# A change to a kernel

A Trainium2 kernel in raw Bass. Each change is traced through the code before it is run; then its result is given, and at the end why.

## The inputs

From the reference program:

~~~python
D_MODEL = 1024
BATCH = 1
SEQ = 2048
DEPTH = 1
DEC_BATCH = 8
DEC_SEQ = 16
PAST_LEN = 4096
CHUNK = 64
HEAD_DIM = 64
SWA_HEADS = 8
SWA_KV_HEADS = 2
SWA_GROUP = SWA_HEADS // SWA_KV_HEADS
WINDOW = 128
WIN_CHUNKS = WINDOW // CHUNK
SWA_WIDTH = SWA_HEADS * HEAD_DIM
SWA_KV_WIDTH = SWA_KV_HEADS * HEAD_DIM
SB_HEADS = 8
SB_WIDTH = SB_HEADS * HEAD_DIM
SB_BLOCK = 128
MEM_TOKENS = 256
MEM_HEADS = 4
MEM_HEAD_DIM = 128
MEM_WIDTH = MEM_HEADS * MEM_HEAD_DIM
N_BRANCH = 3
ROPE_THETA = 10000.0
EPS = 1e-6
IN_SIZES = (SWA_WIDTH, SWA_KV_WIDTH, SWA_KV_WIDTH, SWA_WIDTH,
            SB_WIDTH, SB_WIDTH, SB_WIDTH, SB_WIDTH,
            MEM_WIDTH, MEM_WIDTH, N_BRANCH * D_MODEL)
IN_WIDTH = 2 * SWA_WIDTH + 2 * SWA_KV_WIDTH + 4 * SB_WIDTH + 2 * MEM_WIDTH + N_BRANCH * D_MODEL
kernel_name = 'hybrid_swa_sink_stickbreak_memxattn_step'
_drawn_inputs = setup_inputs
def setup_inputs(seed: int = 0) -> dict:
    key = jax.random.key(seed)
    ks = jax.random.split(key, 24)
    f32 = jnp.float32
    def nrm(k, shape, scale):
        return jax.random.normal(k, shape, f32) * scale
    swa_rows = min(WINDOW, PAST_LEN)
    return {
        'x_prompt': nrm(ks[0], (BATCH, SEQ, D_MODEL), 1.0),
        'x_sample': nrm(ks[1], (DEC_BATCH, DEC_SEQ, D_MODEL), 1.0),
        'mem_prompt': nrm(ks[2], (BATCH, MEM_TOKENS, D_MODEL), 1.0),
        'cache_swa_k': nrm(ks[3], (DEPTH, DEC_BATCH, swa_rows, SWA_KV_HEADS, HEAD_DIM), 1.0),
        'cache_swa_v': nrm(ks[4], (DEPTH, DEC_BATCH, swa_rows, SWA_KV_HEADS, HEAD_DIM), 1.0),
        'cache_sb_k': nrm(ks[5], (DEPTH, DEC_BATCH, PAST_LEN, SB_HEADS, HEAD_DIM), 1.0),
        'cache_sb_v': nrm(ks[6], (DEPTH, DEC_BATCH, PAST_LEN, SB_HEADS, HEAD_DIM), 1.0),
        'cache_mem_k': nrm(ks[7], (DEPTH, DEC_BATCH, MEM_TOKENS, MEM_HEADS, MEM_HEAD_DIM), 1.0),
        'cache_mem_v': nrm(ks[8], (DEPTH, DEC_BATCH, MEM_TOKENS, MEM_HEADS, MEM_HEAD_DIM), 1.0),
        'g_norm': 1.0 + nrm(ks[9], (DEPTH, D_MODEL), 0.02),
        'w_in': nrm(ks[10], (DEPTH, D_MODEL, IN_WIDTH), D_MODEL ** -0.5),
        'swa_sinks': nrm(ks[11], (DEPTH, SWA_HEADS), 0.5),
        'g_mem': 1.0 + nrm(ks[12], (DEPTH, D_MODEL), 0.02),
        'w_mem_kv': nrm(ks[13], (DEPTH, D_MODEL, 2 * MEM_WIDTH), D_MODEL ** -0.5),
        'w_br_a': nrm(ks[14], (DEPTH, SWA_WIDTH, D_MODEL), SWA_WIDTH ** -0.5),
        'w_br_b': nrm(ks[15], (DEPTH, SB_WIDTH, D_MODEL), SB_WIDTH ** -0.5),
        'w_br_c': nrm(ks[16], (DEPTH, MEM_WIDTH, D_MODEL), MEM_WIDTH ** -0.5),
        'w_out': nrm(ks[17], (DEPTH, D_MODEL, D_MODEL), D_MODEL ** -0.5),
        'g_final': 1.0 + nrm(ks[18], (D_MODEL,), 0.02),
    }
def setup_inputs(seed=0):
    import zlib
    import numpy as np
    out = dict(_drawn_inputs(seed))
    spreads = {}
    factors = {'g_norm': 2.819, 'swa_sinks': 64.0, 'g_mem': 2.9, 'g_final': 8.4}
    for name, (base, spread) in spreads.items():
        noise = np.random.default_rng([zlib.crc32(name.encode()), seed]).standard_normal(out[name].shape)
        drawn = base * np.exp(spread * noise) if base else spread * noise
        out[name] = __import__('jax').numpy.asarray(drawn.astype(out[name].dtype))
    for name, factor in factors.items():
        out[name] = (out[name] * factor).astype(out[name].dtype)
    return out
~~~

## The kernel

This version passes the check below. Parts that the changes do not touch are left out, as marked.

~~~python
import concourse.bass as bass
from concourse import mybir
from contextlib import ExitStack
F32 = mybir.dt.float32
F32R = mybir.dt.float32r
BF16 = mybir.dt.bfloat16
ACT = mybir.ActivationFunctionType
ALU = mybir.AluOpType
AX = mybir.AxisListType
P = 128
D = 1024
KC = D // P
SEQ = 2048
DB, DT = 8, 16
# ... lines 15 to 17 left out
MEM = 256
# ... lines 19 to 25 left out
QA, KA, VA, GA, QB, KB, VB, GB, QC, GC, GM = 0, 4, 5, 6, 10, 14, 18, 22, 26, 30, 34
GROUPS = [(0, 512), (512, 512), (1024, 512), (1536, 384), (1920, 256)]
class Bank:
    def __init__(self, nc, stack, tag):
        self.nc, self.stack, self.tag, self.sems = nc, stack, tag, []
# ... lines 31 to 33 left out
    def sb(self, name, shape, dtype=F32):
        return self.stack.enter_context(self.nc.sbuf_tensor(f"{self.tag}_{name}", shape, dtype))
    def ps(self, name, shape=(P, 512), dtype=F32):
        return self.stack.enter_context(self.nc.psum_tensor(f"{self.tag}_{name}", list(shape), dtype))
    def sem(self, name):
        self.sems.append(self.nc.alloc_semaphore(f"{self.tag}_{name}"))
        return self.sems[-1]
def f32(ap):
    return ap.bitcast(F32)
def wait(eng, sem, count):
    if not isinstance(count, int) or count > 0:
        eng.wait_ge(sem, count)
def phase_normalize(nc, block, d, hid, ident, w_raw, w_hi, w_lo):
    tiles = [("m", 0), ("m", 1)] + [("x", t) for t in range(NT + 1)]
    LAST = len(tiles) - 1
# ... lines 49 to 51 left out
    with ExitStack() as stack:
        m = Bank(nc, stack, "nrm")
        hid_m = [m.sb(f"hidden_mem_{n}", [P, KC, MEM], F32R) for n in ("hi", "lo")]
# ... lines 55 to 68 left out
        squared, rooted, inverted, scaled, turned, hi_done, lo_done = (m.sem(x) for x in (
            "squared", "rooted", "inverted", "scaled", "turned", "hi_done", "lo_done"))
        w_loaded = [m.sem(f"w_loaded{u}") for u in (0, 1)]
        w_hi_done, w_lo_done = m.sem("w_hi_done"), m.sem("w_lo_done")
# ... lines 73 to 217 left out
        return m, dict(turned=turned, scaled=scaled, lo_done=lo_done, w_lo_done=w_lo_done, kv_summed=kv_summed, kv_out=kv_out,
                       rows_copied=rows_copied, tiles=len(tiles), chunks=NMC)
# ... lines 220 to 226 stand in the diff
    Z, R, ZR, YC, TB = 4, 4, 3, 2, 3
# ... lines 228 to 234 left out
        c, (first, width) = chunks[n // G][0], GROUPS[n % G]
# ... lines 236 to 261 left out
        w_loaded = [m.sem(f"w_loaded{u}") for u in (0, 1)]
        w_hi_done, w_lo_done = m.sem("w_hi_done"), m.sem("w_lo_done")
        summed, emptied, turned, rows_copied = (m.sem(x) for x in ("summed", "emptied", "turned", "rows_copied"))
        cos_done, sin_done, rope_done = (m.sem(x) for x in ("cos_done", "sin_done", "rope_done"))
        z_stored = [m.sem(f"z_stored{s}") for s in range(Z)]
# ... lines 267 to 271 left out
        hid_stored = m.sem("hid_stored")
# ... lines 273 to 275 left out
            sp.wait_ge(nrm["turned"], nrm["tiles"])
# ... lines 277 to 336 left out
            act.wait_ge(nrm["turned"], nrm["tiles"])
# ... lines 338 to 467 left out
def phase_stick(nc, block, d, ident, hid_last, w_raw, w_hi, w_lo, places, prj, prj_bank):
# ... lines 469 to 473 left out
    N = len(units)
    def width(n):
        _, kind, a, b = units[n]
# ... lines 477 to 482 left out
    kblocks = [n for n in decodes if units[n][3] != NEW]
# ... lines 484 to 501 stand in the diff
    def shares():
# ... lines 503 to 518 left out
    share, rest_of_gates = shares()
    ends_in = {seg[0]: s for s, seg in enumerate(share) if seg and seg[2] == KC}
    ended_at = {s: p for p, s in ends_in.items()}
# ... lines 522 to 525 left out
    with ExitStack() as stack:
# ... lines 527 to 530 left out
        early, q_split = places[0:2], places[2:4]
        k_split = [early, [m.sb(f"k_{x}1", [P, SEQ], F32R) for x in ("hi", "lo")]]
# ... lines 533 to 540 left out
        a_t = [m.sb(f"a_t{i}", [P, 2, 512]) for i in (0, 1)]
# ... lines 542 to 546 left out
        od = m.sb("od", [P, P])
        g_out = m.sb("g_out", [P, 512])
# ... lines 549 to 552 left out
        mask_loaded, masks, zeroed, ones_set = (m.sem(x) for x in ("mask_loaded", "masks", "zeroed", "ones_set"))
        kq_loaded = [m.sem(f"kq_loaded{g}") for g in range(4)]
        v_loaded, early_loaded = m.sem("v_loaded"), m.sem("early_loaded")
        gate_loaded = [m.sem(f"gate_loaded{i}") for i in (0, 1)]
        u_stored = [m.sem(f"u_stored{i}") for i in (0, 1)]
# ... lines 558 to 562 left out
        z_done, sig_done, left_done, a_done = (m.sem(x) for x in ("z_done", "sig_done", "left_done", "a_done"))
        a_turned, a_copied = ([m.sem(f"{x}{i}") for i in (0, 1)] for x in ("a_turned", "a_copied"))
        o_added, o_taken, gated = (m.sem(x) for x in ("o_added", "o_taken", "gated"))
# ... lines 566 to 572 stand in the diff
            beta[n] = betas[x % 4]
        for x, n in enumerate(news):
            beta[n] = beta_new[x % 2]
        def beta_before(n):
            ring, size = (news, 2) if n in news else (wide, 4)
            x = ring.index(n) - size
# ... lines 579 to 588 stand in the diff
            return slice(first, first + w)
        @block.sync
        def _(sp):
# ... lines 592 to 615 left out
            def load_new(r, a):
# ... lines 617 to 619 left out
                else:
                    sp.wait_ge(zeroed, 2)
                for hp in (0, 1):
                    sp.dma_start(qd[a][HD * hp:HD * hp + HD, :, DT * hp:DT * hp + DT],
# ... lines 624 to 632 stand in the diff
                queries = f32(early[0][:, :]).rearrange("p (c n) -> p c n", c=8)
                for kv in (0, 1):
# ... lines 635 to 640 stand in the diff
# ... lines 641 to 645 left out
            for sem, count in prj["rows_stored"]:
                sp.wait_ge(sem, count)
# ... lines 648 to 654 stand in the diff
# ... lines 655 to 663 left out
# ... lines 664 to 669 stand in the diff
# ... lines 670 to 686 left out
        def _(pe):
            def gates(p, k0, k1):
                v, c, off, w = gpieces[p]
                x = GC_N * v + c
                if k0 == 0:
                    if x < 2:
                        pe.wait_ge(prj["w_lo_done"], prj["chunks"] - 1 + x)
                    wait(pe, w_lo_done, x - 1)
                    if p >= 1 and bank_before(p) >= 0:
                        pe.wait_ge(g_emptied, bank_before(p) + 1)
# ... lines 697 to 703 stand in the diff
                    last = pe.matmul(out, w_lo[x % 2][:, k, :], hi, start=False, stop=k == KC - 1)
                if k1 == KC:
                    last.then_inc(g_summed, 1)
# ... lines 707 to 807 left out
            for s in range(N + LAG_O):
# ... lines 809 to 814 left out
                if 0 <= s - LAG_T < N:
# ... lines 816 to 830 stand in the diff
                wait(act, w_loaded, 16 * (x - 2))
                act.wait_ge(g_summed, w_last[x - 2] + 1)
                act.activation(w_hi[x % 2][:, :, :], w_raw[:, :, :], ACT.Copy).then_inc(w_hi_done, 1)
            def after_piece(p):
# ... lines 835 to 846 stand in the diff
# ... lines 847 to 853 left out
            def copy_k(n):
# ... lines 855 to 859 left out
# ... lines 860 to 867 stand in the diff
                if s - 1 in ended_at:
                    after_piece(ended_at[s - 1])
                if s < N:
# ... lines 871 to 880 stand in the diff
            for a in (0, 1):
                dve.memset(qd[a][:, :, :], 0.0).then_inc(zeroed, 1)
# ... lines 883 to 935 left out
            def copy_k(n):
# ... lines 937 to 939 left out
                for c in (0, 2):
                    dve.wait_ge(kd_turned, 4 * i + c + 1)
# ... lines 942 to 947 stand in the diff
                    dve.wait_ge(a_turned[p], n + 1 if p == 0 else with_two(n))
                    dve.tensor_copy(a_t[n % 2][0:keys, p, 0:cols], turn_bank[0:keys, p, 0:cols]).then_inc(a_copied[p], 1)
            for s in range(N + LAG_O):
# ... lines 951 to 954 left out
                if 0 <= s - LAG_T < N:
# ... lines 956 to 972 stand in the diff
            def after_piece(p):
                store_gates(p)
                if p in w_last and w_last.index(p) + 2 < WN:
                    pool.wait_ge(g_summed, p + 1)
                    rest_w(w_last.index(p) + 2)
# ... lines 978 to 1004 left out
            for s in range(N + LAG_O + 1):
                if s - 1 in ended_at:
                    after_piece(ended_at[s - 1])
                if s < N:
# ... lines 1009 to 1023 stand in the diff
              35: ("on", 0, 0), 38: ("n", 1, 0), 44: ("on", 1, 0)}
# ... lines 1025 to 1027 left out
    N = len(units)
    at = {u: n for n, u in enumerate(units)}
    soft = [n for n in range(N) if units[n][0] in ("w", "m", "s", "n")]
# ... lines 1031 to 1038 left out
    zT, qk = d["zT"], d["qkT"]
# ... lines 1040 to 1043 left out
    with ExitStack() as stack:
        m = Bank(nc, stack, "att")
        wk, wv = m.sb("wk", [P, DB, P]), m.sb("wv", [P, DB, P])
# ... lines 1047 to 1065 stand in the diff
        top, neg_top, sink_gap, sink_exp, total, inverse = ([m.sb(f"{x}{i}", [P, 4]) for i in (0, 1)] for x in (
# ... lines 1067 to 1074 stand in the diff
        masks_loaded, sinks_loaded = m.sem("masks_loaded"), m.sem("sinks_loaded")
# ... lines 1076 to 1080 left out
        masks, negs, zeroed, wq_done = m.sem("masks"), m.sem("negs"), m.sem("zeroed"), m.sem("wq_done")
        k_hi_done, k_lo_done, q_hi_done, q_lo_done = (m.sem(x) for x in ("k_hi_done", "k_lo_done", "q_hi_done", "q_lo_done"))
        scored, topped, negated, gapped, exped = (m.sem(x) for x in ("scored", "topped", "negated", "gapped", "exped"))
        wholed, totaled, normed, turned, added = (m.sem(x) for x in ("wholed", "totaled", "normed", "turned", "added"))
        act_copied, dve_copied = m.sem("act_copied"), m.sem("dve_copied")
        taken = [m.sem(f"taken{i}") for i in (0, 1)]
        wk_loaded, wq_loaded, mq_loaded, sg_loaded, od_loaded = (m.sem(x) for x in (
            "wk_loaded", "wq_loaded", "mq_loaded", "sg_loaded", "od_loaded"))
# ... lines 1089 to 1094 stand in the diff
            elif n in by_dve:
                eng.wait_ge(dve_copied, upto(n, by_dve))
# ... lines 1097 to 1102 left out
        def _(sp):
# ... lines 1104 to 1109 stand in the diff
                    for hp in (0, 1):
# ... lines 1111 to 1128 left out
            def load_s_values(b):
                if b >= 4:
# ... lines 1131 to 1137 stand in the diff
            sp.dma_start(sinks[:, :], d["swa_sinks"][0, :].partition_broadcast(P)).then_inc(sinks_loaded, 16)
            sp.dma_start(f32(mk_lo[:, :, :]), d["mT"][0:4, :, :].rearrange("c p n -> p c n")).then_inc(mk_loaded, 16)
# ... lines 1140 to 1185 left out
        def _(pe):
# ... lines 1187 to 1308 left out
            for sem, count in stk["a_copied"]:
                pe.wait_ge(sem, count)
            pe.wait_ge(*stk["o_taken"])
# ... lines 1312 to 1317 stand in the diff
                    turn(s - LAG_T)
# ... lines 1319 to 1321 left out
        def _(act):
# ... lines 1323 to 1342 left out
            def copy_t(n):
# ... lines 1344 to 1350 left out
                else:
                    act.activation(prob_t[x % 2][:, :, :], t_bank[:, :, :], ACT.Copy).then_inc(act_copied, 1)
# ... lines 1353 to 1364 stand in the diff
                tok = slice(512 * x, 512 * x + 512)
# ... lines 1366 to 1449 left out
            dve.tensor_scalar(neg_sinks[:, :].rearrange("p (x v j) -> p x v j", x=2, v=2), sinks[:, :].rearrange("p (v x j) -> p x v j", x=2, v=2),
# ... lines 1451 to 1461 stand in the diff
                    leave(s - LAG_T)
# ... lines 1463 to 1468 left out
                if s == at["tw", 0, 0]:
                    dve.wait_ge(wq_loaded, 16 * 12)
                    dve.tensor_copy(wq_b[:, :, :, :], wq[:, :, :].rearrange("p h (b t) -> p b h t", t=DT)).then_inc(wq_done, 1)
                    dve.tensor_scalar(neg_sink[:, :], sink[:, :], -1.0, None, ALU.mult).then_inc(negs, 1)
# ... lines 1473 to 1478 stand in the diff
                part = (slice(None), slice(None), slice(T % 2 * P, T % 2 * P + P))
# ... lines 1480 to 1487 left out
            def store(p):
                tok = slice(256 * p, 256 * p + 256)
                for bank, last in ((0, ("w", 2 * p + 1, 1)), (1, ("m", 2 * p + 1, 0))):
                    pool.wait_ge(taken[bank], upto(at[last], ends[bank]))
# ... lines 1492 to 1497 stand in the diff
                    store(units[s - LAG_O - 1][1] // 2)
                if s in soft:
                    normalise(s)
            pool.wait_ge(taken[0], upto(at["s", 1, 0], ends[0]))
# ... lines 1502 to 1511 stand in the diff
    N, A = len(order), 4
    late = order.index(8)
    zT = d["zT"]
    gates = zT[GM:GM + 24, :, :].rearrange("(i c) p n -> c p i n", c=KC)
# ... lines 1516 to 1520 left out
    def count(g, c, i):
        return 24 * g + 3 * c + i + 1
    with ExitStack() as stack:
# ... lines 1524 to 1537 stand in the diff
        mean_sq, root, rstd = ([m.sb(f"{n}{i}", [P, 1]) for i in (0, 1)] for n in ("mean_sq", "root", "rstd"))
        bank = [[m.ps(f"y{s}{i}") for i in range(3)] for s in (0, 1)]
        f_bank = [[m.ps(f"f{i}") for i in (0, 1)], bank[0][0:2]]
        w_loaded = [m.sem(f"w_loaded{i}") for i in (0, 1)]
        w_hi_done, w_first_done, w_lo_done = (m.sem(n) for n in ("w_hi_done", "w_first_done", "w_lo_done"))
        u_loaded = [m.sem(f"u_loaded{i}") for i in range(3)]
        u_hi_done, u_lo_done = m.sem("u_hi_done"), m.sem("u_lo_done")
        g_loaded = [m.sem(f"g_loaded{i}") for i in (0, 1)]
        summed, gated, half_merged, merged_done = (m.sem(n) for n in ("summed", "gated", "half_merged", "merged_done"))
# ... lines 1547 to 1553 left out
# ... lines 1554 to 1559 stand in the diff
                cols = slice(c * P, c * P + P)
                if c == 2:
                    sp.wait_ge(w_first_done, 1)
                wait(sp, w_lo_done, c - 2)
                for kv in (0, 1):
                    sp.dma_start(w_raw[c % 2][HD * kv:HD * kv + HD, 0:4, :], w_a[kv, :, :, cols]).then_inc(w_loaded[c % 2], 16)
                sp.dma_start(w_raw[c % 2][:, 4:8, :], w_b[:, :, cols]).then_inc(w_loaded[c % 2], 16)
                sp.dma_start(w_raw[c % 2][:, 8:12, :], w_c[:, :, cols]).then_inc(w_loaded[c % 2], 16)
# ... lines 1568 to 1587 left out
            def load_u(g):
                first, width = GROUP[g]
                for i in range(3):
                    if g:
# ... lines 1592 to 1604 stand in the diff
# ... lines 1605 to 1628 left out
            for n in range(2, N):
                load_x(n)
                if n + A - 2 < N:
# ... lines 1632 to 1640 stand in the diff
                act.activation(w_out(w_hi, c), w_raw[c % 2][:, 0:KC, :], ACT.Copy).then_inc(wo_hi_done, 1)
# ... lines 1642 to 1644 left out
            def square(n):
# ... lines 1646 to 1649 left out
# ... lines 1650 to 1667 stand in the diff
# ... lines 1668 to 1674 left out
        @block.vector
        def _(dve):
            dve.memset(eps[:, :], EPS).then_inc(eps_set, 1)
            def weights(c):
                if c == 4:
                    for sem, n in att["all_stored"]:
                        dve.wait_ge(sem, n)
                dve.wait_ge(w_hi_done, c + 1)
                dve.tensor_tensor(w_lo[:, c, :, :], w_raw[c % 2][:, :, :], f32(w_hi[:, c, :, :]), ALU.subtract).then_inc(w_lo_done, 1)
# ... lines 1684 to 1689 left out
            def finish(n):
# ... lines 1691 to 1700 left out
# ... lines 1701 to 1717 stand in the diff
                    dve.wait_ge(g_loaded[s], 16 * (4 * g + c // 2) + 16)
                    for i in range(3):
                        dve.wait_ge(summed, count(g, c, i))
# ... lines 1721 to 1727 stand in the diff
            for n in range(1, A - 1):
                rest_a(n)
            for n in range(N):
                if n + A - 1 < N:
                    rest_a(n + A - 1)
# ... lines 1733 to 1740 stand in the diff
# ... lines 1741 to 1757 left out
        def _(pe):
# ... lines 1759 to 1780 left out
            for n in range(N):
# ... lines 1782 to 1786 left out
                for half in (0, 1):
                    blocks = slice(4 * half, 4 * half + 4)
                    out = f_bank[u][half][:, :]
                    for k in range(KC):
                        if n == 0 and half == 0:
                            pe.wait_ge(wo_lo_done, k + 1)
                        hi, lo = (w_out(w, k)[:, blocks, :] for w in (w_hi, w_lo))
                        pe.matmul(out, a_hi[slot][:, k, :], hi, start=k == 0, stop=False)
# ... lines 1795 to 1801 stand in the diff
    scratch("zT", [NCH, P, TOK])
# ... lines 1803 to 1810 left out
    with ExitStack() as top:
        block = top.enter_context(nc.Block())
        def hidden(stack, g, width):
            return [stack.enter_context(nc.sbuf_tensor(f"hidden{g}_{n}", [P, KC, width], F32R)) for n in ("hi", "lo")]
        def weights(stack, name, dtype=F32):
            return stack.enter_context(nc.sbuf_tensor(name, [P, KC, P], dtype))
        first = hidden(top, 0, 512)
        places = [h[:, 4 * i:4 * i + 4, :].rearrange("p k n -> p (k n)") for h in first for i in (0, 1)]
        ident = top.enter_context(nc.sbuf_tensor("ident", [P, P], F32))
        with ExitStack() as stack:
            last = hidden(stack, 3, TOK - 1536)
            w_raw = [weights(stack, "w_raw0")]
            w_hi, w_lo = ([weights(stack, f"w_{n}{u}", F32R) for u in (0, 1)] for n in ("hi", "lo"))
            with ExitStack() as front:
                hid = [first, hidden(front, 1, 512), hidden(front, 2, 512), last]
                w_raw.append(weights(front, "w_raw1"))
# ... lines 1827 to 1834 stand in the diff
# ... lines 1835 to 1845 left out
    window, chunk = np.zeros((P, 2, 2 * P)), np.zeros((P, P))
# ... lines 1847 to 1879 left out
~~~

## The check

Each version is built for the chip and then run in the instruction-level simulator with its race detector on. The run must end, and the outputs must be finite and agree with the reference within bounds. A version can fail by a data race, a semaphore race, a deadlock, NaN or inf, wrong values, a read of memory that it has not written, or a refusal by the build. The simulator fills memory that was never written with NaN and refuses most reads of bytes that still belong to an earlier tile.

## Change 1, to the kernel above

~~~diff
--- before.py
+++ after.py
@@ -220,7 +220,7 @@
 def phase_project(nc, block, d, hid, ident, w_raw, w_hi, w_lo, nrm, nrm_bank):
     chunks = ([(c, "rope") for c in range(QA, QA + 4)] + [(KA, "rope"), (VA, "rows")] + [(c, "split") for c in range(QB, QB + 4)]
               + [(c, "both") for c in range(KB, KB + 4)] + [(c, "rows") for c in range(VB, VB + 4)]
-              + [(c, "copy") for c in range(QC, QC + 4)] + [(c, "silu") for g in (GA, GB, GC) for c in range(g, g + 4)])
+              + [(c, "silu") for g in (GA, GB, GC) for c in range(g, g + 4)])
     N, G = len(chunks), len(GROUPS)
     pieces = [(i, g) for i in range(N) for g in range(G)]
     kind = [chunks[i][1] for i, _ in pieces]
@@ -484,18 +484,21 @@
     wide = [n for n in range(N) if n not in news]
     pieces = [1 if n in news else 2 for n in range(N)]
     last_prompt = [max(n for n in prompts if units[n][0] == r) for r in range(ROUNDS)]
+    FIRST = last_prompt[-1] + 2
+    last_piece = {}
     last_of_batch = {n: units[n][0:3:2] for n in decodes if units[n][3] == 0}
     last_of_tile = {n: units[n][0:3:2] for n in prompts if units[n][3] == 0}
     def with_two(n):
         return sum(p == 2 for p in pieces[:n + 1])
     def opens(n):
         return units[n][3] == (NEW if units[n][1] == "d" else units[n][2] // 4)
-    GC_N = 24
+    filler = list(range(GM, GM + 24)) + list(range(QC, QC + 4))
+    GC_N = len(filler)
     token_groups = [3, 0, 1, 2]
     parts = {3: [(0, 384), (384, 256)], 0: [(0, 512)], 1: [(0, 512)], 2: [(0, 512)]}
     gpieces = [(v, c, off, w) for v, g in enumerate(token_groups) for c in range(GC_N) for off, w in parts[g]]
     GN = len(gpieces)
-    LEAD, KEEP = 6, 2
+    LEAD, KEEP = 6, 1
     w_last = [max(p for p in range(GN) if gpieces[p][0:2] == (v, c)) for v in range(4) for c in range(GC_N)]
     WN = len(w_last)
     turn_over = [w_last[GC_N * v + GC_N - 1] for v in range(3)]
@@ -566,7 +569,8 @@
         od_stored = m.sem("od_stored")
         w_loaded, w_hi_done, w_lo_done = m.sem("w_loaded"), m.sem("w_hi_done"), m.sem("w_lo_done")
         g_summed, g_emptied, g_stored = m.sem("g_summed"), m.sem("g_emptied"), m.sem("g_stored")
-        slab_loaded = [m.sem(f"slab_loaded{k}") for k in range(KC)]
+        lead_stored = [m.sem(f"lead_stored{i}") for i in range(4)]
+        slab_loaded = [m.sem(f"slab_loaded{k}") for k in range(KC // 2)]
         first_hi_done, first_lo_done = [m.sem(f"first_{x}_hi_done") for x in "kq"], m.sem("first_lo_done")
         beta = [None] * N
         for x, n in enumerate(wide):
@@ -579,10 +583,17 @@
             return ring[x] if x >= 0 else None
         def bank_of(p):
             return (g_bank, o_bank, turn_bank[:, 0, :], turn_bank[:, 1, :])[p % 4 if p < LEAD else 0]
+        def out_of(p):
+            return a_t[p % 2][:, p // 2 % 2, :] if p < LEAD else g_out
         def bank_before(p):
             return p - 4 if p < LEAD else max(q for q in range(p) if q >= LEAD or q % 4 == 0)
         def first_tile(place):
             return place[:, :].rearrange("p (c n) -> p c n", c=8)[:, :, 0:P]
+        def leads_stored(eng):
+            for i in range(4):
+                eng.wait_ge(lead_stored[i], 16 * len(range(i, LEAD, 4)))
+        def piece_stored(eng, p):
+            eng.wait_ge(g_stored, 16 * (p - LEAD + 1))
         def tokens(p):
             v, _, off, w = gpieces[p]
             first = 512 * token_groups[v] + off
@@ -624,9 +635,15 @@
                                  d["zT"][QB:QB + 4, HD * hp:HD * hp + HD, first:first + DT].rearrange("c p n -> p c n")).then_inc(qd_loaded[a], 16)
                 sp.dma_start(kn[a][:, :, :], d["zT"][KB:KB + 4, :, first:first + DT].rearrange("c p n -> p c n")).then_inc(qd_loaded[a], 16)
             def load_w(x):
-                c = GM + x % GC_N
+                c = filler[x % GC_N]
                 wait(sp, w_lo_done, x - 2)
                 sp.dma_start(w_raw[:, :, :], w_in[:, :, c * P:c * P + P]).then_inc(w_loaded, 16)
+            def load_hidden(v):
+                sp.wait_ge(g_summed, turn_over[v - 1] + 1)
+                for k in range(0, KC, 2):
+                    for h in (0, 1):
+                        sp.dma_start(f32(hid_last[h][:, k:k + 2, 0:512]),
+                                     d["hid"][h, token_groups[v], k:k + 2, :, :].rearrange("k p n -> p k n")).then_inc(slab_loaded[k // 2], 16)
             def load_early():
                 sp.wait_ge(z_done, last_prompt[ROUNDS - 2] + 1)
                 sp.dma_start(f32(early[1][:, :]), d["qkT"][4, :, 0:SEQ]).then_inc(early_loaded, 16)
@@ -635,6 +652,8 @@
                     for hp in (0, 1):
                         sp.dma_start(queries[HD * kv:HD * kv + HD, hp:4:2, :],
                                      d["qkT"][2 * kv:2 * kv + 2, HD * hp:HD * hp + HD, 0:256].rearrange("c p n -> p c n")).then_inc(early_loaded, 16)
+                leads_stored(sp)
+                piece_stored(sp, max(p for p in range(GN) if token_groups[gpieces[p][0]] == 0))
                 sp.dma_start(queries[:, 4:8, :], d["zT"][QC:QC + 4, :, 0:256].rearrange("c p n -> p c n")).then_inc(early_loaded, 16)
             for sem, count in prj["halves_stored"] + prj["rope_stored"]:
                 sp.wait_ge(sem, count)
@@ -648,7 +667,7 @@
             sp.wait_ge(prj["summed"], prj["pieces"] - 3)
             load_v_rows(0)
             load_kq(0, 1)
-            for sem, count in prj["z_stored"]:
+            for sem, count in prj["z_stored"] + prj["hid_stored"]:
                 sp.wait_ge(sem, count)
             load_new(0, 0)
             load_gate(0)
@@ -664,6 +683,8 @@
             for x in range(5, 3 + sum(p < LEAD for p in w_last)):
                 load_w(x)
             for s in range(N + LAG_O):
+                if s - 1 in ended_at and ended_at[s - 1] in turn_over:
+                    load_hidden(turn_over.index(ended_at[s - 1]) + 1)
                 if s - 1 in ended_at and ended_at[s - 1] in w_last and w_last.index(ended_at[s - 1]) + 3 < WN:
                     load_w(w_last.index(ended_at[s - 1]) + 3)
                 if s < N:
@@ -697,7 +718,7 @@
                 out = bank_of(p)[:, 0:w]
                 for k in range(k0, k1):
                     if v and c == 0:
-                        pe.wait_ge(slab_loaded[k], 32 * v)
+                        pe.wait_ge(slab_loaded[k // 2], 32 * v)
                     hi, lo = (h[:, k, off:off + w] for h in hid_last)
                     pe.matmul(out, w_hi[x % 2][:, k, :], hi, start=k == 0, stop=False)
                     pe.matmul(out, w_hi[x % 2][:, k, :], lo, start=False, stop=False)
@@ -816,15 +837,17 @@
                     turn_a(s - LAG_T)
                 turn_k(s + 1, 1)
                 gates_part(s, 1)
-            for p, k0, k1 in rest_of_gates:
-                gates(p, k0, k1)
+            last_piece["tensor"] = gates
         @block.scalar
         def _(act):
             def empty(p):
                 w = gpieces[p][3]
                 act.wait_ge(g_summed, p + 1)
-                wait(act, g_stored, 16 * p)
-                act.activation(g_out[:, 0:w], bank_of(p)[:, 0:w], ACT.Sigmoid).then_inc(g_emptied, 1)
+                if p < LEAD:
+                    wait(act, lead_stored[p % 4], 16 * (p // 4))
+                else:
+                    wait(act, g_stored, 16 * (p - LEAD))
+                act.activation(out_of(p)[:, 0:w], bank_of(p)[:, 0:w], ACT.Sigmoid if gpieces[p][1] < 24 else ACT.Copy).then_inc(g_emptied, 1)
             def round_w(x):
                 if x == 2:
                     act.wait_ge(prj["w_loaded"], prj["raw_loaded"])
@@ -835,12 +858,6 @@
                 empty(p)
                 if p in w_last and w_last.index(p) + 2 < WN:
                     round_w(w_last.index(p) + 2)
-                if p in turn_over:
-                    load_hidden(turn_over.index(p) + 1)
-            def load_hidden(v):
-                for k in range(KC):
-                    for h in (0, 1):
-                        act.dma_start(f32(hid_last[h][:, k, 0:512]), d["hid"][h, token_groups[v], k, :, :]).then_inc(slab_loaded[k], 16)
             def sigmoids(n):
                 w, heads = width(n), 2 if units[n][1] == "p" else 1
                 act.wait_ge(z_done, n + 1)
@@ -860,8 +877,7 @@
                 for c in (1, 3):
                     act.wait_ge(kd_turned, 4 * i + c + 1)
                     act.activation(kd_t[:, c, :], z[n % 2][:, 1, :], ACT.Copy).then_inc(kd_copied[1], 1)
-            for sem, count in prj["hid_stored"]:
-                act.wait_ge(sem, count)
+            act.wait_ge(prj["w_lo_done"], prj["chunks"])
             for p in range(LEAD):
                 after_piece(p)
             for s in range(N + LAG_O + 1):
@@ -871,10 +887,10 @@
                     sigmoids(s)
                 if s + 1 in kblocks:
                     copy_k(s + 1)
-            act.wait_ge(early_loaded, 16 * 6)
-            act.activation(q_split[0][:, 0:512], f32(early[1][:, 0:512]), ACT.Copy).then_inc(first_hi_done[0], 1)
-            for p, _, _ in rest_of_gates:
-                after_piece(p)
+                if s == FIRST:
+                    act.wait_ge(early_loaded, 16 * 6)
+                    act.activation(q_split[0][:, 0:512], f32(early[1][:, 0:512]), ACT.Copy).then_inc(first_hi_done[0], 1)
+            last_piece["scalar"] = after_piece
         @block.vector
         def _(dve):
             dve.wait_ge(prj["summed"], prj["pieces"])
@@ -942,6 +958,8 @@
                     dve.tensor_copy(kd_t[:, c, :], z[n % 2][:, 0, :]).then_inc(kd_copied[0], 1)
             def copy_a(n):
                 w, prompt = width(n), units[n][1] == "p"
+                if n == 0:
+                    leads_stored(dve)
                 wait(dve, o_added, n - 1)
                 keys, cols = (DT, P) if w == DT else (P, w if prompt else w // 2)
                 for p in range(pieces[n]):
@@ -956,17 +974,20 @@
                     copy_a(s - LAG_T)
                 if s < N:
                     scans(s)
-            first_k, first_q, first_q_hi = early[1][:, 0:512], first_tile(early[0]), first_tile(q_split[1])
-            dve.wait_ge(first_hi_done[0], 1)
-            dve.tensor_tensor(first_k, f32(first_k), f32(q_split[0][:, 0:512]), ALU.subtract).then_inc(first_lo_done, 1)
-            dve.wait_ge(first_hi_done[1], 1)
-            dve.tensor_tensor(first_q, f32(first_q), f32(first_q_hi), ALU.subtract).then_inc(first_lo_done, 1)
+                if s == FIRST + 1:
+                    first_k = early[1][:, 0:512]
+                    dve.wait_ge(first_hi_done[0], 1)
+                    dve.tensor_tensor(first_k, f32(first_k), f32(q_split[0][:, 0:512]), ALU.subtract).then_inc(first_lo_done, 1)
+                if s == FIRST + 2:
+                    first_q, first_q_hi = first_tile(early[0]), first_tile(q_split[1])
+                    dve.wait_ge(first_hi_done[1], 1)
+                    dve.tensor_tensor(first_q, f32(first_q), f32(first_q_hi), ALU.subtract).then_inc(first_lo_done, 1)
         @block.gpsimd
         def _(pool):
             def store_gates(p):
                 c, w = gpieces[p][1], gpieces[p][3]
                 pool.wait_ge(g_emptied, p + 1)
-                pool.dma_start(d["zT"][GM + c, :, tokens(p)], g_out[:, 0:w]).then_inc(g_stored, 16)
+                pool.dma_start(d["zT"][filler[c], :, tokens(p)], out_of(p)[:, 0:w]).then_inc(lead_stored[p % 4] if p < LEAD else g_stored, 16)
             def rest_w(x):
                 pool.wait_ge(w_hi_done, x - 1)
                 pool.tensor_tensor(w_lo[x % 2][:, :, :], w_raw[:, :, :], f32(w_hi[x % 2][:, :, :]), ALU.subtract).then_inc(w_lo_done, 1)
@@ -1009,15 +1030,16 @@
                     multiply(s)
                 if 0 <= s - LAG_O < N:
                     store(s - LAG_O)
-            pool.wait_ge(early_loaded, 16 * 6)
-            pool.wait_ge(z_done, last_prompt[-1] + 1)
-            pool.tensor_copy(first_tile(q_split[1]), f32(first_tile(early[0]))).then_inc(first_hi_done[1], 1)
-            for p, _, _ in rest_of_gates:
-                after_piece(p)
+                if s == FIRST:
+                    pool.wait_ge(early_loaded, 16 * 6)
+                    pool.wait_ge(z_done, last_prompt[-1] + 1)
+                    pool.tensor_copy(first_tile(q_split[1]), f32(first_tile(early[0]))).then_inc(first_hi_done[1], 1)
+            last_piece["gpsimd"] = after_piece
         return m, dict(o_taken=(o_taken, N), g_summed=(g_summed, GN), g_emptied=(g_emptied, GN), a_copied=[(a_copied[0], N), (a_copied[1], with_two(N - 1))],
-                       sig_done=(sig_done, N), first_lo_done=(first_lo_done, 2), g_stored=(g_stored, 16 * GN), od_stored=(od_stored, 16 * 8),
+                       sig_done=(sig_done, N), first_lo_done=(first_lo_done, 2), tail=last_piece, last=(GN - 1, 0, KC),
+                       queries_stored=[(g_stored, 16 * (turn_over[2] - LEAD + 1))], g_stored=[(g_stored, 16 * (GN - LEAD))], od_stored=(od_stored, 16 * 8),
                        u_stored=[(u_stored[i], 16 * 8) for i in (0, 1)])
-def phase_attend(nc, block, d, ident, places, stk):
+def phase_attend(nc, block, d, ident, places, stk, output):
     tiles = [u for T in range(NT) for u in (("w", T, 0), ("w", T, 1), ("m", T, 0))]
     sample = {6: ("tw", 0, 0), 8: ("tm", 0, 0), 12: ("s", 0, 0), 14: ("tm", 1, 0), 16: ("tm", 2, 0), 18: ("s", 1, 0), 20: ("tm", 3, 0),
               22: ("od", 0, 0), 25: ("n", 0, 0), 27: ("tm", 4, 0), 29: ("tm", 5, 0), 31: ("tm", 6, 0), 33: ("tm", 7, 0),
@@ -1047,19 +1069,22 @@
         wk_t = m.sb("wk_t", [P, DB, P])
         wk_new, wv_new = m.sb("wk_new", [P, SMP]), m.sb("wv_new", [DT, DB, P])
         wq, wq_b = m.sb("wq", [P, 8, SMP]), m.sb("wq_b", [P, DB, 8, DT])
+        od = m.sb("od", [P, DB, P])
+        s_mk = [m.sb(f"s_mk{i}", [P, 2, 512]) for i in (0, 1)]
+        s_mk_t = [m.sb(f"s_mk_t{i}", [P, 4, MEM]) for i in range(4)]
+        o_rows = m.sb("o_rows", [P, 4, P])
         mq = m.sb("mq", [P, 4, SMP + DT])
-        s_mk = [m.sb(f"s_mk{i}", [P, 2, 512]) for i in (0, 1)]
         s_mv = [m.sb(f"s_mv{i}", [P, 2, 512]) for i in range(4)]
-        s_mk_t = [m.sb(f"s_mk_t{i}", [P, 4, MEM]) for i in range(4)]
-        od = m.sb("od", [P, DB, P])
-        o_rows = m.sb("o_rows", [P, 4, P])
         k_hi, k_lo = places[2], places[1]
         v_rows = m.sb("v_rows", [P, NT, P])
         mv = m.sb("mv", [P, 2, 512])
         prob = [m.sb(f"prob{i}", [P, 4, 256]) for i in range(4)]
+        mk_hi = m.sb("mk_hi", [P, 4, MEM], F32R)
         q_hi = [places[3][:, :].rearrange("p (c n) -> p c n", c=8), m.sb("q_hi1", [P, 8, 256], F32R)]
         q_lo = [places[0][:, :].rearrange("p (c n) -> p c n", c=8), m.sb("q_lo1", [P, 8, 256], F32R)]
-        mk_hi, mk_lo = m.sb("mk_hi", [P, 4, MEM], F32R), m.sb("mk_lo", [P, 4, MEM], F32R)
+        mk_lo = m.sb("mk_lo", [P, 4, MEM], F32R)
+        mask, chunk = m.sb("mask", [P, 2, 512], F32R), m.sb("chunk", [P, P], F32R)
+        mask_raw, chunk_raw = m.sb("mask_raw", [P, 2, 256]), m.sb("chunk_raw", [P, P])
         prob_t = [m.sb(f"prob_t{i}", [P, 2, 512]) for i in (0, 1)]
         sinks, neg_sinks = m.sb("sinks", [P, 8]), m.sb("neg_sinks", [P, 8])
         sink, neg_sink = m.sb("sink", [P, 1]), m.sb("neg_sink", [P, 1])
@@ -1067,8 +1092,6 @@
             "top", "neg_top", "sink_gap", "sink_exp", "total", "inverse"))
         gate = [m.sb(f"gate{i}", [P, 8, 256]) for i in (0, 1)]
         s_gate = m.sb("s_gate", [P, 12, SMP])
-        mask, chunk = m.sb("mask", [P, 2, 512], F32R), m.sb("chunk", [P, P], F32R)
-        mask_raw, chunk_raw = m.sb("mask_raw", [P, 2, 256]), m.sb("chunk_raw", [P, P])
         s_bank = [m.ps(f"s{i}", [P, 4, 256]) for i in (0, 1)]
         t_bank = m.ps("t_bank", [P, 2, 512])
         o_bank = [m.ps(f"o{i}") for i in (0, 1)]
@@ -1089,6 +1112,7 @@
         smk_loaded = [m.sem(f"smk_loaded{i}") for i in (0, 1)]
         smv_loaded = [m.sem(f"smv_loaded{i}") for i in range(4)]
         s_stored = m.sem("s_stored")
+        stack.close()
         def copied(eng, n):
             if n in by_act:
                 eng.wait_ge(act_copied, upto(n, by_act))
@@ -1104,6 +1128,9 @@
             def load_q(p):
                 if p >= 2:
                     sp.wait_ge(scored, upto(at["m", 2 * p - 3, 0], soft))
+                if p == 4:
+                    for sem, count in stk["g_stored"]:
+                        sp.wait_ge(sem, count)
                 tok = slice(256 * p, 256 * p + 256)
                 dst = q_lo[p % 2]
                 for kv in (0, 1):
@@ -1131,7 +1158,7 @@
                     sp.wait_ge(added, upto(at["n", 0, 0], soft))
                 sp.dma_start(s_mv[b % 4][:, :, :], d["cache_mem_v"][0, b].rearrange("(i p) h e -> p i (h e)", p=P)).then_inc(smv_loaded[b % 4], 16)
             sp.wait_ge(*stk["o_taken"])
-            for sem, count in stk["u_stored"]:
+            for sem, count in stk["u_stored"] + stk["queries_stored"]:
                 sp.wait_ge(sem, count)
             sp.dma_start(chunk_raw[:, :], d["c_chunk"]).then_inc(masks_loaded, 16)
             sp.dma_start(mask_raw[:, :, :], d["c_window"]).then_inc(masks_loaded, 16)
@@ -1312,6 +1339,8 @@
             for s in range(N + LAG_O):
                 if s == LAG_O:
                     pe.wait_ge(*stk["g_emptied"])
+                if s == 2:
+                    stk["tail"]["tensor"](*stk["last"])
                 if s in soft:
                     scores(s)
                 if 0 <= s - LAG_T < N:
@@ -1353,12 +1382,16 @@
             act.wait_ge(mk_loaded, 16)
             act.activation(mk_hi[:, :, :], f32(mk_lo[:, :, :]), ACT.Copy).then_inc(k_hi_done, 1)
             for s in range(N + LAG_O):
+                if s == 2:
+                    stk["tail"]["scalar"](stk["last"][0])
                 if s - LAG_T in by_act:
                     copy_t(s - LAG_T)
                 if s in k_split_at:
                     round_k(k_split_at[s])
                 if s in soft:
                     exps(s)
+                if s >= N - 3:
+                    output["scalar"](act, s - N + 3)
         @block.vector
         def _(dve):
             def rest_k(x):
@@ -1451,11 +1484,12 @@
                               -1.0, None, ALU.mult).then_inc(negs, 1)
             dve.wait_ge(k_hi_done, 1)
             dve.tensor_tensor(mk_lo[:, :, :], f32(mk_lo[:, :, :]), f32(mk_hi[:, :, :]), ALU.subtract).then_inc(k_lo_done, 1)
-            dve.wait_ge(*stk["g_summed"])
-            dve.memset(wq[:, :, :], 0.0).then_inc(zeroed, 1)
-            dve.memset(mq[:, :, :], 0.0).then_inc(zeroed, 1)
             dve.wait_ge(negs, 1)
             for s in range(N + LAG_O):
+                if s == 2:
+                    dve.wait_ge(*stk["g_summed"])
+                    dve.memset(wq[:, :, :], 0.0).then_inc(zeroed, 1)
+                    dve.memset(mq[:, :, :], 0.0).then_inc(zeroed, 1)
                 if s in soft:
                     tops(s)
                 if s - LAG_T in by_dve:
@@ -1473,6 +1507,8 @@
                     dve.wait_ge(negs, 2)
                 if s - LAG_O in ends[0] or s - LAG_O in ends[1]:
                     take(s - LAG_O)
+                if s >= N:
+                    output["vector"](dve, s - N)
         @block.gpsimd
         def _(pool):
             def round_q(T):
@@ -1492,6 +1528,10 @@
                     pool.dma_start(d["uT"][8 * bank:8 * bank + 4, :, tok].rearrange("c p n -> p c n"),
                                    gate[p % 2][:, 4 * bank:4 * bank + 4, :]).then_inc(stored[p % 2], 16)
             for s in range(N + LAG_O + 1):
+                if s == 2:
+                    stk["tail"]["gpsimd"](stk["last"][0])
+                if s == N:
+                    output["gpsimd"](pool)
                 if s in round_at:
                     round_q(round_at[s])
                 if s - LAG_O - 1 in [at["m", 2 * p + 1, 0] for p in range(PAIRS)]:
@@ -1502,10 +1542,10 @@
             pool.wait_ge(dve_copied, len(by_dve))
             for c in (0, 4, 8):
                 pool.dma_start(d["uT"][c:c + 4, :, SEQ:TOK].rearrange("c p n -> p c n"), s_gate[:, c:c + 4, :]).then_inc(s_stored, 16)
-        return m, dict(sample_turned=(turned, at["on", 1, 0] + 1), exped=(exped, len(soft)),
+        return m, dict(first_dead=(turned, at["tm", DB - 1, 0] + 1), scored=(scored, len(soft)), exped=(exped, len(soft)),
                        copied=[(act_copied, len(by_act)), (dve_copied, len(by_dve))], taken=[(taken[i], len(ends[i])) for i in (0, 1)],
                        stored=stored, all_stored=[(stored[i], 16 * PAIRS) for i in (0, 1)] + [(s_stored, 48)])
-def phase_output(nc, block, d, places, stk, att):
+def phase_output(nc, block, d, ident, hidden0, places, stk):
     GROUP = [(0, 512), (512, 512), (1536, 320), (1856, 320), (1024, 512)]
     LAST = len(GROUP) - 1
     order = list(range(8)) + list(range(12, NT + 1)) + list(range(8, 12))
@@ -1524,14 +1564,15 @@
         m = Bank(nc, stack, "out")
         w_raw = [m.sb(f"w_raw{i}", [P, 12, P]) for i in (0, 1)]
         u_raw, u_hi = m.sb("u_raw", [P, 12, 512]), m.sb("u_hi", [P, 12, 512], F32R)
-        w_hi, w_lo = (m.sb(f"w_{n}", [P, KC, 12, P], F32R) for n in ("hi", "lo"))
+        w_hi = m.sb("w_hi", [P, KC, 12, P], F32R)
         gate = [m.sb(f"gate{i}", [P, 3, 512]) for i in (0, 1)]
+        w_lo = m.sb("w_lo", [P, KC, 12, P], F32R)
         merged = [m.sb(f"merged{i}", [P, 512]) for i in (0, 1)]
-        u_lo = [places[k // 8][:, k % 8, :] for k in range(12)]
+        u_lo = [hidden0[k // 8][:, k % 8, :] for k in range(12)]
         def tile_place(u, j):
             return u[:, 2 * j:2 * j + 2, :].rearrange("p a (b n) -> p (a b) n", b=4)
-        a_hi = [tile_place(places[1], 2)] + [tile_place(u_hi, j) for j in range(1, A)]
-        a_lo = [tile_place(places[1], 3)] + [tile_place(places[0], j) for j in range(1, A)]
+        a_hi = [tile_place(hidden0[1], 2)] + [tile_place(u_hi, j) for j in range(1, A)]
+        a_lo = [tile_place(hidden0[1], 3)] + [tile_place(hidden0[0], j) for j in range(1, A)]
         wide = [u_raw[:, 2 * j:2 * j + 2, :].rearrange("p a n -> p (a n)") for j in range(6)]
         x, y, g_row, squares = wide[0:2], wide[2:4], wide[4], wide[5]
         eps = m.sb("eps", [P, 1])
@@ -1554,6 +1595,35 @@
         y_stored = [m.sem(f"y_stored{i}") for i in (0, 1)]
         def w_out(w, c):
             return w[:, c, 0:KC, :]
+        def round_weights(act, c):
+            act.wait_ge(w_loaded[c % 2], 64 * (c // 2) + 64)
+            act.activation(w_hi[:, c, :, :], w_raw[c % 2][:, :, :], ACT.Copy).then_inc(w_hi_done, 1)
+        def round_u(act, g, k):
+            width = GROUP[g][1]
+            if k % 4 == 0:
+                act.wait_ge(u_loaded[k // 4], 16 * g + 16)
+                if g:
+                    act.wait_ge(summed, count(g - 1, KC - 1, k // 4))
+            act.activation(u_hi[:, k, 0:width], u_raw[:, k, 0:width], ACT.Copy).then_inc(u_hi_done, 1)
+        def rest_u(dve, g, k):
+            width = GROUP[g][1]
+            dve.wait_ge(u_hi_done, 12 * g + k + 1)
+            dve.tensor_tensor(u_lo[k][:, 0:width], u_raw[:, k, 0:width], f32(u_hi[:, k, 0:width]), ALU.subtract).then_inc(u_lo_done, 1)
+        def ahead_act(act, x):
+            if x == 0:
+                round_weights(act, 0)
+            if x in (1, 2):
+                round_u(act, 0, 2 * x - 2)
+                round_u(act, 0, 2 * x - 1)
+        def ahead_dve(dve, x):
+            if x in (1, 2):
+                rest_u(dve, 0, 2 * x - 2)
+                rest_u(dve, 0, 2 * x - 1)
+        def ahead_pool(pool):
+            pool.wait_ge(w_hi_done, 1)
+            pool.tensor_tensor(w_lo[:, 0, :, :], w_raw[0][:, :, :], f32(w_hi[:, 0, :, :]), ALU.subtract).then_inc(w_first_done, 1)
+        stack.close()
+        att_bank, att = phase_attend(nc, block, d, ident, places, stk, dict(scalar=ahead_act, vector=ahead_dve, gpsimd=ahead_pool))
         @block.sync
         def _(sp):
             def weights(c):
@@ -1592,13 +1662,13 @@
                         sp.wait_ge(u_lo_done, 12 * g - 8 + 4 * i)
                     sp.dma_start(u_raw[:, 4 * i:4 * i + 4, 0:width],
                                  d["uT"][4 * i:4 * i + 4, :, first:first + width].rearrange("c p n -> p c n")).then_inc(u_loaded[i], 16)
-            sp.wait_ge(*att["sample_turned"])
+            sp.wait_ge(*att["first_dead"])
             weights(0)
             for sem in att["stored"]:
                 sp.wait_ge(sem, 32)
             load_u(0)
             weights(1)
-            sp.wait_ge(*stk["g_stored"])
+            sp.wait_ge(*att["scored"])
             for g, (first, width) in enumerate(GROUP):
                 tok = slice(first, first + width)
                 for c in range(KC):
@@ -1632,9 +1702,6 @@
                     load_a(n + A - 2)
         @block.scalar
         def _(act):
-            def weights(c):
-                act.wait_ge(w_loaded[c % 2], 64 * (c // 2) + 64)
-                act.activation(w_hi[:, c, :, :], w_raw[c % 2][:, :, :], ACT.Copy).then_inc(w_hi_done, 1)
             def out_weights(c):
                 act.wait_ge(wo_loaded[c % 2], 16 * (c // 2) + 16)
                 act.wait_ge(summed, count(LAST, c, 2))
@@ -1650,18 +1717,17 @@
                 act.activation(squares, y[u], ACT.Square, accum_out=mean_sq[u][:, :]).then_inc(squared, 1)
                 act.wait_ge(squared, n + 1)
                 act.activation(root[u][:, :], mean_sq[u][:, :], ACT.Sqrt, scale=1.0 / D, bias=eps[:, :]).then_inc(rooted, 1)
-            for g, (first, width) in enumerate(GROUP):
-                if g == 0:
-                    weights(0)
+            for k in range(4, 12):
+                if k == 8:
+                    round_weights(act, 1)
+                round_u(act, 0, k)
+            for sem, n in att["taken"]:
+                act.wait_ge(sem, n)
+            for c in range(2, KC):
+                round_weights(act, c)
+            for g in range(1, LAST + 1):
                 for k in range(12):
-                    if k % 4 == 0:
-                        act.wait_ge(u_loaded[k // 4], 16 * g + 16)
-                        if g:
-                            act.wait_ge(summed, count(g - 1, KC - 1, k // 4))
-                    act.activation(u_hi[:, k, 0:width], u_raw[:, k, 0:width], ACT.Copy).then_inc(u_hi_done, 1)
-                if g == 0:
-                    for c in range(1, KC):
-                        weights(c)
+                    round_u(act, g, k)
             round_a(0)
             for c in range(KC):
                 out_weights(c)
@@ -1701,17 +1767,14 @@
                 dve.reciprocal(rstd[u][:, :], root[u][:, :]).then_inc(inverted, 1)
                 dve.wait_ge(inverted, n + 1)
                 dve.scalar_tensor_tensor(y[u], y[u], rstd[u][:, :], g_row, ALU.mult, ALU.mult).then_inc(normed, 1)
-            def rest_u(g, i):
-                width = GROUP[g][1]
-                for k in range(4 * i, 4 * i + 4):
-                    dve.wait_ge(u_hi_done, 12 * g + k + 1)
-                    dve.tensor_tensor(u_lo[k][:, 0:width], u_raw[:, k, 0:width], f32(u_hi[:, k, 0:width]), ALU.subtract).then_inc(u_lo_done, 1)
-            for i in range(3):
-                rest_u(0, i)
+            for k in range(4, 12):
+                if k == 8:
+                    weights(1)
+                rest_u(dve, 0, k)
             for g, (first, width) in enumerate(GROUP):
                 for c in range(KC):
                     s = c % 2
-                    if g == 0 and c + 1 < KC:
+                    if g == 0 and 1 <= c < KC - 1:
                         weights(c + 1)
                     if g == LAST and c == 3:
                         rest_a(0)
@@ -1721,7 +1784,8 @@
                         tile = gate[s][:, i, 0:width]
                         dve.tensor_tensor(tile, bank[s][i][:, 0:width], tile, ALU.mult).then_inc(gated, 1)
                         if c == KC - 1 and g < LAST:
-                            rest_u(g + 1, i)
+                            for k in range(4 * i, 4 * i + 4):
+                                rest_u(dve, g + 1, k)
                     if g == LAST:
                         out_weights(c)
             dve.wait_ge(row_loaded, 16)
@@ -1733,8 +1797,6 @@
                 finish(n)
         @block.gpsimd
         def _(pool):
-            pool.wait_ge(w_hi_done, 1)
-            pool.tensor_tensor(w_lo[:, 0, :, :], w_raw[0][:, :, :], f32(w_hi[:, 0, :, :]), ALU.subtract).then_inc(w_first_done, 1)
             for g, (first, width) in enumerate(GROUP):
                 for c in range(KC):
                     s = c % 2
@@ -1795,7 +1857,7 @@
                         pe.matmul(out, a_hi[slot][:, k, :], lo, start=False, stop=False)
                         last = pe.matmul(out, a_lo[slot][:, k, :], hi, start=False, stop=k == KC - 1)
                 last.then_inc(f_summed, 1)
-        return m
+        return att_bank, m
 def build(nc, d):
     def scratch(name, shape, dtype=F32):
         d[name] = nc.dram_tensor(f"scratch_{name}", shape, dtype, kind="Internal").ap()
@@ -1827,8 +1889,7 @@
                 nrm_bank, nrm = phase_normalize(nc, block, d, hid, ident, w_raw, w_hi, w_lo)
                 prj_bank, prj = phase_project(nc, block, d, hid, ident, w_raw, w_hi, w_lo, nrm, nrm_bank)
             stk_bank, stk = phase_stick(nc, block, d, ident, last, w_raw[0], w_hi, w_lo, places, prj, prj_bank)
-        att_bank, att = phase_attend(nc, block, d, ident, places, stk)
-        out_bank = phase_output(nc, block, d, first, stk, att)
+        att_bank, out_bank = phase_output(nc, block, d, ident, first, places, stk)
     for bank in (stk_bank, att_bank, out_bank):
         bank.clear()
     nc.all_engine_barrier()
~~~

### Trace

**Step 1. Hunks in order.**
- phase_project: drops the four QC "copy" chunks, so 30 chunks and 150 pieces remain.
- phase_stick constants: FIRST, last_piece, filler (28 chunks) and KEEP 2→1.
- Semaphores: adds lead_stored (4); slab_loaded goes 8→4.
- out_of, leads_stored and piece_stored are new. load_w goes through filler, and load_hidden moves from act to sp.
- load_early gains two waits, and sp gains hid_stored.
- PE slab index becomes k//2. The last piece is handed to attend.
- act: leads go into a_t, Copy is used for QC, and w_lo_done replaces the hid_stored wait.
- First-tile splits move into the loops at FIRST, FIRST+1 and FIRST+2.
- attend: SBUF order changes, stack.close(), extra store waits, the tail piece at s == 2, and output work in the last slots.
- output: w_hi, gate, w_lo are reordered, the rounding helpers are shared, and attend is nested.

**Step 2. Project parity.** 4+1+1+4+4+4+12 = 30 chunks, against 34. Both are even, so the handover `prj["w_lo_done"], prj["chunks"] - 1 + x` still matches w buffer x%2. `pieces - 3` means groups 0 and 1 of the last chunk are summed, for 150 as for 170.

**Step 3. Pieces.** Group 3 has two parts: 56 pieces, 0..55. Then 56..83 (group 0), 84..111 (group 1), 112..139 (group 2). GN = 140, WN = 112, turn_over = [55, 83, 111]. Weights follow x = 28v + c.

**Step 4. Leads.** p = 0..5 go to a_t0[0], a_t1[0], a_t0[1], a_t1[1], a_t0[0], a_t1[0]. p = 4 waits lead_stored[0] ≥ 16, the store of p = 0, the same bytes. Totals are 32, 32, 16, 16, equal to `16 * len(range(i, LEAD, 4))`. DVE waits for these at n == 0, before its first a_t write. p = 6 waits for nothing on g_out, p = 7 waits 16, and p = 139 waits 16*133. Each store is issued only after the previous one on its semaphore landed, so no increments mix.

**Step 5. Are project bytes under a_t free when act writes them?** `g_summed ≥ 1` on act follows every project matmul on PE, and the new `act.wait_ge(prj["w_lo_done"], prj["chunks"])` covers readers of w_raw1. The removed hid_stored wait also covered DMA reads of hidden tiles. The address of a_t depends on lines 533 to 540, and the place where hid stores are issued is left out. This stays open. For DRAM, sp now waits for hid_stored before any load_hidden.

**Step 6. load_hidden on sp.** It waits `turn_over[v-1] + 1`, so PE has finished with hid_last. Each slab gets two DMAs, 32 per v, and PE waits 32*v on k//2. The second round is issued only after pieces that consumed the first, so no count can be filled early. At step s, sp waits for a piece that PE ends in step s-1, whose loads precede it.

**Step 7. Could load_early block sp for good?** It waits for piece 83, while sp must also feed load_w. It already waits for the last prompt of the last round but one. With shares spread over all slots, about 100 of 140 pieces should be done there. The call site and shares() are not printed, so this is an estimate. early_loaded is 1+4+1 = 6 DMAs, as waited.

**Step 8. First-tile splits.** Act at FIRST has passed `z_done` for last_prompt[-1] in sigmoids, so places[2] is free. Pool waits for it explicitly. DVE at FIRST+1 and FIRST+2 needs only act and pool step FIRST, behind it. Both DVE blocks must fall below N + LAG_O; LAG_O is unprinted.

**Step 9. QC consumers.** p = 0, 1 lie in group 0, covered by queries_stored (piece 111, 16*106). p = 2, 3 end at token 1023, group 1, also covered. p = 4, 5 are group 2 and p = 6, 7 group 3: `if p == 4` waits for 16*134, all stores. The output gate loads on sp follow that wait in sp's order, which replaces the dropped one.

**Step 10. Tail at s == 2.** It reads hid_last, w_hi1 and w_lo1, in bytes 0..61440 above hidden0 and ident. The reordered attend places wk..s_mv there (s_mv begins near 58112); v_rows, mv, prob, q and masks lie above. DVE memsets wq and mq after `g_summed` GN, placed at s == 2, so PE is not starved by them. PE waits g_emptied GN at s == LAG_O before o banks. x = 111 needs w_lo_done 110 and g_emptied 139, both met. act and pool need no weight 113. The sp waits before wk and s_mk loads and the address of g_out are left out.

**Step 11. Output bytes under attend.** w_raw 0..12288 and u_raw 12288..36864 cover wk to most of s_mk1. first_dead is the turn of tm 7, the last reader of s_mk, and wv and wq_b finished with the earlier s units. Loading is safe there.
- Act at N-3 writes w_hi[0], 61440..67584, over s_mv. exps(N-3) waited for scores that follow the n,1 products on in-order PE.
- u_hi 0..3, 36864..45056, covers the s_mk tail and s_mk_t, dead after the n,1 scores.
- Pool at s == N writes w_lo[0], 122880..129024, over q_lo1, mk_lo and mask. Is N-1 scored? Pool's normalise(N-1) depends on its exponentials, hence its scores.
- DVE's w_lo[1] ends at 135168, over 256 bytes of prob_t0 at 134912. DVE has already taken the last output, so PE has read prob_t.
- Gate, 110592..122880, lies over q_hi1 and q_lo1; sp waits `att["scored"]`.
- w_hi[2..7] cover v_rows and prob; act waits for all taken.

**Step 12. Order of helper work.** Act issues w 0, k 0..3, then 4..7, w 1, k 8..11, w 2..7. DVE follows: k 0..3 at x = 1, 2, then 4..7, weights(1), 8..11, weights(2..7) through `1 <= c < KC - 1`. The counts agree. This needs LAG_O ≥ 3, as the pipeline suggests. w_hi_done ≥ 1 on pool is met from act's N-3, and w_raw0 comes from sp, whose waits there are already satisfied. Output space is the same set reordered, and semaphores net zero.

**Step 13. Weighing.** Every printed count and overlap closes. The riskiest new access is act's write of leads into a_t over project memory. The lines that close it as far as printed are `act.wait_ge(prj["w_lo_done"], prj["chunks"])` and the g_summed wait. The remaining risk there is a data race with hid stores; a stall in load_early comes second. The forecast is a pass.

Verdict before the run: it passes the check (chance of passing: 69 in 100).

### Result

The version failed with a data race.

~~~text
RaceCondition: Single-core race (core 0)
WRITE(out_w_lo) without proper synchronization with prior op READ(att_gate0) that updates att_stored0 to 112, but this WRITE only waited on att_stored0 >= 96. The prior op is SDMA packets on SWDGE queue 0 (qPoolDynamic) engines 0,1,2,3,4,5,6,7,8,9,10,11,12,13,14,15 (#418 on engine 0).
Prior Instruction I-29962 :  PL DMACopy wait:S[att_taken0]>=16 out=[dt.float32@scratch_uT_set+1536:[[2176, 128], [278528, 4], [1, 256]]] in=[dt.float32@att_gate0_set:[[2048, 128], [256, 4], [1, 256]]] queue=qPoolDynamic mode=Copy oob_is_err=True cce_op=AluOpType.bypass single_packet=False ant_dge_precooked=False  update:S[att_stored0]+=16
Current Instruction I-30524 : DVE TensorTensor wait:S[out_w_hi_done]>=4 out=[dt.float32r@out_w_lo_set+4608:[[12288, 128], [1, 1536]]] in=[dt.float32@out_w_raw1_set:[[1536, 128], [1, 1536]], dt.float32@out_w_hi_set+4608:[[12288, 128], [1, 1536]]] op=AluOpType.subtract  update:S[out_w_lo_done]++1
~~~

## Trying a fix

The DVE write at `out_w_lo` + 4608 is chunk 3 (3 * 1536 elements). The DMA reading `att_gate0` is a pool output store that raises `att_stored0` to 112, while the write had waited only for 96. Recounted from the printed sizes, `w_lo` now starts at 122880, since `gate` precedes it (formerly 110592), so chunk 3 covers 141312 to 147456. In attend, `prob_t` ends at 143104 and `gate[0]` starts a few hundred bytes later. The `w_lo` and `gate` reordering lines moved chunk 3 into it, but `if c == 4:` in DVE's `weights` still holds only chunk 4. The repair must place the `all_stored` wait before chunk 3. Chunk 2 ends at 141312, inside `prob_t`. Moving the wait keeps the new layout and the early work.

~~~diff
--- before.py
+++ after.py
@@ -1743,5 +1743,5 @@
             dve.memset(eps[:, :], EPS).then_inc(eps_set, 1)
             def weights(c):
-                if c == 4:
+                if c == 3:
                     for sem, n in att["all_stored"]:
                         dve.wait_ge(sem, n)
~~~

DVE issues chunks in order, so `all_stored` (128 on each gate semaphore, 48 on `s_stored`) now precedes chunk 3 and every later one, and it covers `gate`, `s_gate` and the small tiles. The stores need attend work and the early output work issued within it, pool's chunk 0 included, but never chunk 3, so no cycle appears. Chunks 1 and 2 touch `prob_t`, which PE has read before the last take. A later fault, for instance in left-out loads, could still have been hidden, but the printed overlaps close. Chance of passing: 86 in 100.

The patched version passed the check.

The run confirms that waiting for `all_stored` before chunk 3 cures the race; the patched version was not run on a chip. The wait also covers `gate[1]` and `s_gate`, which chunk 3 does not touch, so overlap of that chunk with their stores is given up. Waiting before chunk 3 only for the stores of `gate[0]`, and before chunk 4 for the rest, would be a finer mend. Allocating `w_lo` before `gate` again is not a mend by itself: it clears chunk 3 of `gate[0]`, but puts output's `gate` tiles at 159744, over attend's `s_gate`, and no printed wait on sp covers the stores of `s_gate` before the gate loads. The cause's "still holds only chunk 4" is false: DVE issues in order, so chunks 5 to 7 were held too.

## Why change 1 failed

The deciding rule is that the full completion count of a DMA shows that it has finished, its reads of SBUF included, and a lower count does not. It is in the Trainium skill, on the page "DMA: Bandwidth & Descriptors". Before the change, chunk 3 ended at 135168 and `gate[0]` began near 136300, so `if c == 4` stood early enough.

A chip has no other ordering either, so `uT` could be stored wrong; how often was not measured.

The trace in hindsight. Step 11 went wrong. It placed `w_lo[0]` and "w_lo[1] ends at 135168", checked `w_hi[2..7]`, and never placed `w_lo[2]` to `w_lo[7]`. Nor did it place attend's `gate`. Two more additions of 6144 to its own 135168, and 8192 for `prob_t` added to its own 134912, would have shown the overlap.

Step 12 listed `weights(2..7)` but did not ask whether the unchanged `if c == 4` still stood before the first slice that touches a stored tile. The diff moved both sides: `w_lo` up by 12288 bytes and `gate` up by 7168.

Step 13's "Every printed count and overlap closes" is therefore false. Its named risk, leads in `a_t` against hidden stores, stands unchanged in the patched version, which passed. The feared stall in `load_early` did not appear there either.

To carry over. When a change reorders SBUF allocations in phases that share bytes, place every slice of each moved tensor against the earlier phase's last accesses, the reads of its store DMAs included. Then recheck any wait tied to a fixed slice index, such as `c == 4`, even if its line is unchanged.
